# A change to a kernel

A Trainium2 kernel in Tile. Each change is traced through the code before it is run; then its result is given, and at the end why.

## The inputs

From the reference program:

~~~python
D_MODEL = 1024
BATCH = 1
SEQ = 512
DEPTH = 2
GRID_W = 64
CTX_LEN = 256
N_MIXERS = 2
N_A = (DEPTH + 1) // 2
N_B = DEPTH // 2
MLA_HEADS = 8
QK_NOPE = 128
QK_ROPE = 64
V_DIM = 128
QK_DIM = QK_NOPE + QK_ROPE
Q_LORA = 384
KV_LORA = 256
ROPE_THETA = 10000.0
Q_BLOCK = 128
GM_CHUNK = 128
GM_GROUPS = 8
GM_HALF = 2 * D_MODEL
GM_GROUP_DIM = GM_HALF // GM_GROUPS
FFN_HIDDEN = 4 * D_MODEL
N_MOD = 6
EPS = 1e-6
kernel_name = "hybrid_mla_gmlp_prefix_dit"
_drawn_inputs = setup_inputs
def setup_inputs(seed: int = 0) -> dict:
    key = jax.random.key(seed)
    ks = jax.random.split(key, 32)
    D = D_MODEL
    def nrm(k, shape, scale):
        return jax.random.normal(k, shape, jnp.float32) * scale
    def gain(k, shape):
        return 1.0 + 0.05 * jax.random.normal(k, shape, jnp.float32)
    return {
        "x": nrm(ks[0], (BATCH, SEQ, D), 1.0),
        "c": nrm(ks[1], (BATCH, D), 1.0),
        "ctx": nrm(ks[2], (BATCH, CTX_LEN, D), 1.0),
        "c_ctx": nrm(ks[3], (D,), 1.0),
        "ada_w": nrm(ks[4], (DEPTH, D, N_MOD * D), 0.5 * D ** -0.5),
        "ada_b": nrm(ks[5], (DEPTH, N_MOD * D), 0.01),
        "norm_mix_g": gain(ks[6], (DEPTH, D)),
        "norm_ffn_g": gain(ks[7], (DEPTH, D)),
        "mla_wq_a": nrm(ks[8], (N_A, D, Q_LORA), D ** -0.5),
        "mla_q_a_norm": gain(ks[9], (N_A, Q_LORA)),
        "mla_wq_b": nrm(ks[10], (N_A, Q_LORA, MLA_HEADS * QK_DIM), Q_LORA ** -0.5),
        "mla_wkv_a": nrm(ks[11], (N_A, D, KV_LORA + QK_ROPE), D ** -0.5),
        "mla_kv_a_norm": gain(ks[12], (N_A, KV_LORA)),
        "mla_wkv_b": nrm(ks[13], (N_A, KV_LORA, MLA_HEADS * (QK_NOPE + V_DIM)), KV_LORA ** -0.5),
        "mla_q_norm": gain(ks[14], (N_A, QK_DIM)),
        "mla_k_norm": gain(ks[15], (N_A, QK_DIM)),
        "mla_wo": nrm(ks[16], (N_A, MLA_HEADS * V_DIM, D), (MLA_HEADS * V_DIM) ** -0.5),
        "gm_w_in": nrm(ks[17], (N_B, D, 2 * GM_HALF), D ** -0.5),
        "gm_ln_g": gain(ks[18], (N_B, GM_HALF)),
        "gm_ln_b": nrm(ks[19], (N_B, GM_HALF), 0.02),
        "gm_ws": nrm(ks[20], (N_B, GM_GROUPS, GM_CHUNK, GM_CHUNK), GM_CHUNK ** -0.5),
        "gm_bs": gain(ks[21], (N_B, GM_GROUPS, GM_CHUNK)),
        "gm_w_out": nrm(ks[22], (N_B, GM_HALF, D), GM_HALF ** -0.5),
        "ffn_w1": nrm(ks[23], (DEPTH, D, FFN_HIDDEN), D ** -0.5),
        "ffn_w2": nrm(ks[24], (DEPTH, FFN_HIDDEN, D), FFN_HIDDEN ** -0.5),
    }
def setup_inputs(seed=0):
    import zlib
    import numpy as np
    out = dict(_drawn_inputs(seed))
    spreads = {}
    factors = {'ctx': 5.172,
     'norm_mix_g': 3.273,
     'mla_q_a_norm': 8.0,
     'mla_kv_a_norm': 8.0,
     'mla_q_norm': 8.0,
     'mla_k_norm': 8.0,
     'gm_ln_g': 5.787,
     'gm_ln_b': 25.782,
     'gm_bs': 5.685,
     'norm_ffn_g': 4.388}
    for name, (base, spread) in spreads.items():
        noise = np.random.default_rng([zlib.crc32(name.encode()), seed]).standard_normal(out[name].shape)
        drawn = base * np.exp(spread * noise) if base else spread * noise
        out[name] = __import__('jax').numpy.asarray(drawn.astype(out[name].dtype))
    for name, factor in factors.items():
        out[name] = (out[name] * factor).astype(out[name].dtype)
    return out
~~~

## The kernel

This version passes the check below. Parts that the changes do not touch are left out, as marked.

~~~python
from contextlib import ExitStack, contextmanager
from types import SimpleNamespace
import concourse.bass as bass
import concourse.tile as tile
from concourse import mybir
from concourse.masks import make_identity
from concourse._compat import with_exitstack
F32 = mybir.dt.float32
F32R = mybir.dt.float32r
BF16 = mybir.dt.bfloat16
AF = mybir.ActivationFunctionType
ALU = mybir.AluOpType
AX = mybir.AxisListType
P = 128
D = 1024
KT = D // P
SEQ = 512
CTX = 256
TOK = CTX + SEQ
NT = TOK // P
NL = SEQ // P
HEADS = 8
NOPE = 128
ROPE = 64
QK = NOPE + ROPE
QL = 384
KVL = 256
EPS = 1e-6
NP, WP = 1, 14
SP = 1, 255, 255
QD, KV = 2, 2
GT = 1, 5, 1, 5
XA, UB, NB, WA = 4, 3, (2, 2), 3
OL = 300
TICK, TICKN = 8, 2
OPN = [(1, 1, 1, 1), (0, 1, 1, 2), (0, 0, 4)]
PM, PS, PT, OB, BG, RB, DIRECT = 2, 1, 3, 4, 400, 4, 0
@with_exitstack
def hybrid_dit_kernel(
    ctx: ExitStack, tc: tile.TileContext,
    x, c, cx, c_ctx, ada_w, ada_b, norm_mix_g, norm_ffn_g,
    wq_a, q_a_norm, wq_b, wkv_a, kv_a_norm, wkv_b, q_norm, k_norm, wo,
    gm_w_in, gm_ln_g, gm_ln_b, gm_ws, gm_bs, gm_w_out, ffn_w1, ffn_w2,
    rope_cos, rope_sin, out,
):
    nc = tc.nc
    PE, ACT, DVE, POOL = nc.tensor, nc.scalar, nc.vector, nc.gpsimd
    SBUF, PSUM = bass.MemoryType.SB, bass.MemoryType.PSUM
    def pool(stack, name, bufs=1, space=SBUF, side="left"):
        return stack.enter_context(tc.tile_pool(name=name, bufs=bufs, space=space, side=side, reuse_waits="tile"))
    @contextmanager
    def later(offset):
        with tc.high_priority(offset=-offset):
            yield
    per = pool(ctx, "per")
    raws = pool(ctx, "raws")
    def split(src, hi, lo, scale=None, eng=DVE):
        if scale is None:
            ACT.copy(out=hi, in_=src)
            eng.tensor_tensor(out=lo, in0=src, in1=hi.bitcast(F32), op=ALU.subtract)
        else:
            ACT.activation(out=hi, in_=src, func=AF.Copy, scale=scale)
            DVE.scalar_tensor_tensor(out=lo, in0=src, scalar=scale, in1=hi.bitcast(F32),
                                     op0=ALU.mult, op1=ALU.subtract)
    def mm3(o, wh, wl, mh, ml, start, stop):
        PE.matmul(o, lhsT=wh, rhs=mh, start=start, stop=False)
        PE.matmul(o, lhsT=wh, rhs=ml, start=False, stop=False)
        PE.matmul(o, lhsT=wl, rhs=mh, start=False, stop=stop)
    class Weights:
        def __init__(self, wp, size, n):
            self.wp, self.size, self.n = wp, size, n
        def load(self, w, k0, nk, c0, n, name):
            r = raws.tile([P, D], F32, tag="wr", bufs=RB, name=name + "r")
            r = r[:, :nk * n].rearrange("p (k n) -> p k n", k=nk)
            nc.sync.dma_start(out=r, in_=w[k0 * P:(k0 + nk) * P, c0:c0 + n].rearrange("(k p) n -> p k n", p=P))
            return r
        def __call__(self, w, k0, nk, c0, n, name, eng=DVE, after=()):
            bg_state["calls"] = bg_state.get("calls", 0) + 1
            for _ in range(TICKN if bg_state["calls"] > TICK else 0):
                tick()
            r = self.load(w, k0, nk, c0, n, name)
            hi = self.wp.tile([P, self.size], F32R, tag="wh", bufs=self.n, name=name + "h")
            lo = self.wp.tile([P, self.size], F32R, tag="wl", bufs=self.n, name=name + "l")
            hi = hi[:, :nk * n].rearrange("p (k n) -> p k n", k=nk)
            lo = lo[:, :nk * n].rearrange("p (k n) -> p k n", k=nk)
            with ExitStack() as es:
                for ins in after:
                    es.enter_context(tc.issue_after(ins))
                split(r, hi, lo, eng=eng)
            return hi, lo
    ident = per.tile([P, P], F32, name="ident")
    make_identity(nc, ident)
    ones = per.tile([P, P], F32, name="ones")
    POOL.memset(ones, 1.0)
    mhalf = per.tile([P, 16], F32, name="mhalf")
    POOL.memset(mhalf, -0.5)
    def rsq(o, in_, scale, eps, tmp):
        DVE.tensor_scalar(out=tmp, in0=in_, scalar1=scale, scalar2=eps, op0=ALU.mult, op1=ALU.add)
        POOL.tensor_tensor(out=o, in0=tmp, in1=mhalf[:, :o.shape[-1]], op=ALU.pow)
    xT = per.tile([P, KT, SEQ], F32, name="xT")
    cols = per.tile([P, 87], F32, name="cols")
    adab = per.tile([P, 96], F32, name="adab")
    mod = per.tile([P, 2, 6, KT], F32, name="mod")
    sil = per.tile([P, KT, 2], F32, name="sil")
    c4 = per.tile([P, KT, 4], F32R, name="c4")
    sel = per.tile([4, 2], F32, name="sel")
    am = per.tile([P, KT, 2], F32, name="am")
    bm = per.tile([P, KT, 2], F32, name="bm")
    gqk = per.tile([P, 1], F32, name="gqk")
    rb0 = per.tile([P, SEQ // 2], F32, name="rb0")
    nst = per.tile([P, 2, 2, 2, 2, 2], F32, name="nst")
    G_MIX, G_FFN, G_QA, G_KVA, G_LN, B_LN = 16, 32, 48, 51, 55, 71
    DVE.tensor_tensor(out=sel, in0=ident[:4, 0:2], in1=ident[:4, 2:4], op=ALU.add)
    bg_state = {}
    def ada_steps():
        order = [(0, 2), (0, 3), (0, 4), (0, 5), (1, 0), (1, 1), (1, 2), (1, 3), (1, 4), (1, 5)]
        for l, ch in order:
            acc = bg_state["sb"].tile([P, D], F32, tag="ada_acc", bufs=1, name=f"acc{l}{ch}")
            for k in range(KT):
                r = bg_state["sb"].tile([P, D], F32, tag="ada_r", bufs=2, name=f"adr{l}{ch}{k}")
                nc.gpsimd.dma_start(out=r, in_=ada_w[l][k * P:(k + 1) * P, ch * D:(ch + 1) * D])
                if l == 1:
                    if k == 0:
                        DVE.tensor_scalar(out=acc, in0=r, scalar1=sil[:, 0, 0:1], scalar2=None, op0=ALU.mult)
                    else:
                        DVE.scalar_tensor_tensor(out=acc, in0=r, scalar=sil[:, k, 0:1], in1=acc, op0=ALU.mult, op1=ALU.add)
                else:
                    for hf in (slice(0, D // 2), slice(D // 2, D)):
                        POOL.tensor_tensor(out=(acc if k == 0 else r)[:, hf], in0=r[:, hf],
                                           in1=sil[:, k, 0:1].to_broadcast([P, D // 2]), op=ALU.mult)
                        if k:
                            POOL.tensor_tensor(out=acc[:, hf], in0=acc[:, hf], in1=r[:, hf], op=ALU.add)
                if k < KT - 1:
                    yield
            o = bg_state["pt"](f"adr_o{l}{ch}")
            for b in range(KT):
                PE.matmul(o[:, b:b + 1], lhsT=acc[:, b * P:(b + 1) * P], rhs=ones[:, :1], start=True, stop=True)
            i = (l * 6 + ch) * KT
            DVE.tensor_tensor(out=mod[:, l, ch, :], in0=o[:, :KT], in1=adab[:, i:i + KT], op=ALU.add)
            if ch in (1, 4):
                g = (G_MIX if ch == 1 else G_FFN) + l * KT
                DVE.scalar_tensor_tensor(out=mod[:, l, ch, :], in0=mod[:, l, ch, :], scalar=1.0, in1=cols[:, g:g + KT],
                                         op0=ALU.add, op1=ALU.mult)
            yield
    ada = ada_steps()
    bg_state.update(left=80, keep=48)
    def ada_step(n=1):
        for _ in range(n):
            if bg_state["left"] > bg_state["keep"]:
                bg_state["left"] -= 1
                with later(BG):
                    if "after" in bg_state:
                        with tc.issue_after(bg_state["after"]):
                            next(ada)
                    else:
                        next(ada)
    def tick():
        if bg_state.get("tick"):
            ada_step()
    att = ExitStack()
    ap_ = pool(att, "att")
    ckv_h = ap_.tile([P, 2, TOK], F32R, name="ckv_h")
    ckv_l = ap_.tile([P, 2, TOK], F32R, name="ckv_l")
    cq_h = ap_.tile([P, 3, SEQ], F32R, name="cq_h")
    cq_l = ap_.tile([P, 3, SEQ], F32R, name="cq_l")
    rh = ap_.tile([P, TOK], F32R, name="rh")
    rl = ap_.tile([ROPE, TOK], F32R, name="rl")
    epk = ap_.tile([P, NT], F32, name="epk")
    cosT = ap_.tile([P, NT, ROPE], F32, name="cosT")
    sinT = ap_.tile([P, NT, ROPE], F32, name="sinT")
    gq_b = ap_.tile([P, ROPE], F32, name="gq_b")
    gk_b = ap_.tile([P, ROPE], F32, name="gk_b")
    junk = ap_.tile([P, 384], BF16, name="junk")
    def rope(eng, o, v, n, rep, tmp, t0):
        def tab(T):
            return T[:, t0:t0 + n, :].unsqueeze(2).to_broadcast([P, n, rep, ROPE])
        eng.tensor_tensor(out=o, in0=v, in1=tab(cosT), op=ALU.mult)
        for a in range(4):
            b = a ^ 1
            eng.tensor_tensor(out=tmp[:, :, :, a * 16:a * 16 + 16], in0=v[:, :, :, b * 16:b * 16 + 16],
                              in1=tab(sinT)[:, :, :, a * 16:a * 16 + 16], op=ALU.mult)
        eng.tensor_tensor(out=o, in0=o, in1=tmp, op=ALU.add)
    at = SimpleNamespace()
    Ks, Vs, Qs, Os = {}, {}, {}, {}
    HALF_T = SEQ // 2
    rkd = pool(ctx, "rkd", space=bass.MemoryType.DRAM).tile([HEADS, TOK], F32, name="rkd")
    def kv_proj(h):
        wh, wl = at.W(wkv_b, 0, 2, h * 256, 256, f"wkb{h}")
        vh = at.hp.tile([P, NT, P], F32R, tag="vh", bufs=3, name=f"vh{h}")
        vl = at.hp.tile([P, NT, P], F32R, tag="vl", bufs=3, name=f"vl{h}")
        kh = at.hp.tile([P, TOK], F32R, tag="kh", bufs=2, name=f"kh{h}")
        kl = at.hp.tile([P, TOK], F32R, tag="kl", bufs=2, name=f"kl{h}")
        rk = at.hp.tile([P, TOK], F32, tag="rk", bufs=2, name=f"rk{h}")
        Ks[h], Vs[h] = (kh, kl, rk), (vh, vl)
        st = at.hp.tile([P, 3, NT], F32, tag="st", bufs=2, name=f"st{h}")
        T = None
        for u in range(3):
# ... lines 198 to 203 left out
            kn = at.hp.tile([P, 2, NOPE], F32, tag="kn", bufs=2, name=f"kn{h}{u}")
# ... lines 205 to 208 left out
            if u != 1:
                T = at.pt(f"kt{h}{u}")
# ... lines 211 to 217 left out
        DVE.scalar_tensor_tensor(out=st[:, 1, :], in0=st[:, 0, :], scalar=1.0 / QK, in1=epk, op0=ALU.mult, op1=ALU.add)
        POOL.tensor_tensor(out=st[:, 2, :], in0=st[:, 1, :], in1=mhalf[:, :NT], op=ALU.pow)
# ... lines 220 to 222 left out
    def q_proj(p):
        ws = [at.W(wq_b, k, 1, p * 384, 384, f"wqb{p}{k}") for k in range(3)]
        qh = at.hq.tile([P, 2, SEQ], F32R, tag="qh", bufs=2, name=f"qh{p}")
        ql = at.hq.tile([P, 2, SEQ], F32R, tag="ql", bufs=2, name=f"ql{p}")
        sq = [at.hq.tile([P, SEQ], F32R, tag="sq", bufs=4, name=f"sq{p}{h}") for h in range(2)]
        rq = at.hq.tile([P, NL, 2, 3], F32, tag="rq", bufs=2, name=f"rq{p}")
        Qs[p] = (qh, ql, sq, rq)
        for u in range(2):
            T = at.pt(f"qt{p}{u}").rearrange("p (h n) -> p h n", h=2)
            qg = at.hq.tile([P, 2, 2, ROPE], F32, tag="qg", bufs=1, name=f"qg{p}{u}")
            qp = at.hq.tile([P, 2, 2, ROPE], F32, tag="qp", bufs=1, name=f"qp{p}{u}")
            qtm = at.hq.tile([P, 2, 2, ROPE], F32, tag="qtm", bufs=1, name=f"qtm{p}{u}")
            for j in range(2):
# ... lines 236 to 242 left out
                qn = at.hq.tile([P, 2, NOPE], F32, tag="qn", bufs=2, name=f"qn{p}{t}")
# ... lines 244 to 253 left out
            qs = at.hq.tile([P, 2, 2, 2, ROPE], F32R, tag="qs", bufs=1, name=f"qs{p}{u}")
            split(qp, qs[:, :, :, 0, :], qs[:, :, :, 1, :])
            T = at.pt(f"qrt{p}{u}")
# ... lines 257 to 262 left out
            us = slice(2 * u, 2 * u + 2)
            DVE.tensor_scalar(out=rq[:, us, :, 1], in0=rq[:, us, :, 0], scalar1=QK * EPS, scalar2=None, op0=ALU.add)
            POOL.tensor_tensor(out=rq[:, us, :, 2], in0=rq[:, us, :, 1],
                               in1=mhalf[:, :4].rearrange("p (t h) -> p t h", h=2), op=ALU.pow)
            yield
    def drain(g, n=100):
        for _ in range(n):
            if next(g, "end") == "end":
                break
    nka = KVL + ROPE
    with ExitStack() as ini_stack:
        ini = pool(ini_stack, "ini")
        ps = pool(ini_stack, "ps0", space=PSUM)
        bst_ = ExitStack()
        inb = pool(bst_, "inb", side="right")
        W = Weights(inb, 1024, 4)
        def pt(name):
            return ps.tile([P, 512], F32, tag="t", bufs=2, name=name)
        def pa(name):
            return ps.tile([P, 512], F32, tag="a", bufs=6, name=name)
        crow = inb.tile([16, P], F32, name="crow")
        nc.sync.dma_start(out=crow[0:8, :], in_=c.rearrange("l (k p) -> (l k) p", p=P))
        nc.sync.dma_start(out=crow[8:16, :], in_=c_ctx.rearrange("(k p) -> k p", p=P))
        rows = inb.tile([71, P], F32, name="rows")
        r0 = 0
        for v in (norm_mix_g, norm_ffn_g, q_a_norm, kv_a_norm,
                  q_norm[:, :NOPE], k_norm[:, :NOPE], gm_ln_g, gm_ln_b):
            vv = v.rearrange("l (k p) -> (l k) p", p=P) if v.shape[1] > P else v
            n = vv.shape[0]
            nc.scalar.dma_start(out=rows[r0:r0 + n, :], in_=vv)
            r0 += n
        arows = inb.tile([96, P], F32, name="arows")
        nc.scalar.dma_start(out=arows, in_=ada_b.rearrange("l (k p) -> (l k) p", p=P))
        t0 = pt("t_c")
        PE.transpose(t0[:, :16], crow, ident[:16, :16])
        ACT.activation(out=sil.rearrange("p k j -> p j k"), in_=t0[:, :16].rearrange("p (j k) -> p j k", j=2), func=AF.Silu)
        split(sil, c4[:, :, 0:2], c4[:, :, 2:4])
        t1 = pt("t_cols")
        PE.transpose(t1[:, 16:87], rows, ident[:71, :71])
        DVE.tensor_copy(out=cols[:, 16:87], in_=t1[:, 16:87])
        t2 = pt("t_adab")
        PE.transpose(t2[:, :96], arows, ident[:96, :96])
        DVE.tensor_copy(out=adab, in_=t2[:, :96])
        DVE.tensor_tensor(out=gqk, in0=cols[:, 53:54], in1=cols[:, 54:55], op=ALU.mult)
        hh = [ini.tile([P, SEQ], F32R, name=f"hh{k}") for k in range(KT)]
        hl = [ini.tile([P, SEQ], F32R, name=f"hl{k}") for k in range(KT)]
        rsb = inb.tile([P, TOK], F32, name="rsb")
        xcT = inb.tile([P, KT, CTX], F32, name="xcT")
        def ada_quarter(q):
# ... lines 312 to 320 left out
            else:
                row = inb.tile([4, 2, 256], F32, name="adrow", bufs=2)
# ... lines 323 to 338 left out
            def bc(x):
                return x.unsqueeze(2).to_broadcast([P, 2, 2])
# ... lines 341 to 344 left out
        with ExitStack() as xstack:
            xp = pool(xstack, "xp")
            xn = [xp.tile([P, D], F32, name=f"xn{t}") for t in range(NT)]
# ... lines 348 to 352 left out
            ss6 = inb.tile([P, NT], F32, name="ss6")
            rs6 = inb.tile([P, NT], F32, name="rs6")
            rst = inb.tile([P, NT], F32, name="rst")
            for t in range(NT):
                xj = inb.tile([P, D], BF16, tag="xa", bufs=2, name=f"xj{t}")
# ... lines 358 to 373 left out
        rp = [pa("rp0"), pa("rp1")]
# ... lines 375 to 377 left out
        DVE.tensor_copy(out=rsb[:, :CTX], in_=rp[0][:, :CTX])
        DVE.tensor_copy(out=rsb[:, CTX:], in_=rp[1])
        def make_h(k):
            xa = inb.tile([P, TOK], F32, tag="xa", bufs=2, name=f"xa{k}")
            ch = inb.tile([P, CTX], F32R, name="ch", bufs=2)
            cl = inb.tile([P, CTX], F32R, name="cl", bufs=2)
            for j, src, sl, o_h, o_l in ((1, xcT[:, k, :], slice(0, CTX), ch, cl),
                                         (0, xT[:, k, :], slice(CTX, TOK), hh[k], hl[k])):
                A, B = am[:, k, j:j + 1], bm[:, k, j:j + 1]
                DVE.scalar_tensor_tensor(out=xa[:, sl], in0=src, scalar=A, in1=rsb[:, sl], op0=ALU.mult, op1=ALU.mult)
                ACT.activation(out=o_h, in_=xa[:, sl], func=AF.Identity, bias=B)
                DVE.scalar_tensor_tensor(out=o_l, in0=xa[:, sl], scalar=B, in1=o_h.bitcast(F32),
                                         op0=ALU.add, op1=ALU.subtract)
            return ch, cl
        kva = None
        for k in range(KT):
# ... lines 394 to 400 left out
            for t in range(NT):
                a_h, a_l = (ch, cl) if t < 2 else (hh[k], hl[k])
                s = bass.ts(t if t < 2 else t - 2, P)
                mm3(kva[t][:, :nka], a_h[:, s], a_l[:, s], wkh[:, k % 2, :], wkl[:, k % 2, :], k == 0, k == KT - 1)
        wqp = pool(ini_stack, "wqp")
        wqa_h = wqp.tile([P, KT, QL], F32R, name="wqa_h")
        wqa_l = wqp.tile([P, KT, QL], F32R, name="wqa_l")
        for k in range(0, KT, 2):
            r = W.load(wq_a, k, 2, 0, QL, f"wqa{k}")
            split(r, wqa_h[:, k:k + 2, :], wqa_l[:, k:k + 2, :], eng=POOL if SP[2] >> k & 1 else DVE)
        nc.sync.dma_start(out=cosT, in_=rope_cos.rearrange("(t p) r -> p t r", p=P))
        nc.sync.dma_start(out=sinT, in_=rope_sin.rearrange("(t p) r -> p t r", p=P))
        nc.sync.dma_start(out=gq_b, in_=q_norm[:, NOPE:].to_broadcast([P, ROPE]))
        nc.sync.dma_start(out=gk_b, in_=k_norm[:, NOPE:].to_broadcast([P, ROPE]))
        bst_.close()
        hst = ExitStack()
        hp = pool(hst, "hp", side="right")
        W = Weights(hp, 512, WA)
        at.hp, at.W, at.pt, at.pm = hp, W, pt, pa
        kg = hp.tile([P, NT, ROPE], F32, tag="th", bufs=2, name="kg")
        kpe = hp.tile([P, NT, 2, ROPE], F32, tag="rk", bufs=2, name="kpe")
        for t in range(NT):
            st = ini.tile([P, 4], F32, name="kst", bufs=4)
            ACT.activation(out=junk[:, :KVL], in_=kva[t][:, :KVL], func=AF.Square, accum_out=st[:, 0:1])
            ACT.activation(out=junk[:, :ROPE], in_=kva[t][:, KVL:nka], func=AF.Square, accum_out=st[:, 1:2])
            rsq(st[:, 2:3], st[:, 0:1], 1.0 / KVL, EPS, st[:, 3:4])
            DVE.tensor_scalar(out=epk[:, t:t + 1], in0=st[:, 1:2], scalar1=1.0 / QK, scalar2=EPS, op0=ALU.mult, op1=ALU.add)
            ck = wqp.tile([P, QL], F32, tag="ck", name="ck", bufs=3)[:, :KVL]
            DVE.tensor_scalar(out=ck, in0=kva[t][:, :KVL], scalar1=st[:, 2:3], scalar2=None, op0=ALU.mult)
            DVE.tensor_tensor(out=kg[:, t, :], in0=kva[t][:, KVL:nka], in1=gk_b, op=ALU.mult)
            o = pt(f"ckt{t}")
            for j in range(2):
                PE.transpose(o[:, j * P:(j + 1) * P], ck[:, j * P:(j + 1) * P], ident)
            for j in range(2):
                s = slice(t * P, (t + 1) * P)
                split(o[:, j * P:(j + 1) * P], ckv_h[:, j, s], ckv_l[:, j, s], cols[:, G_KVA + j:G_KVA + j + 1])
        cqs = {}
        def latent_q(t):
            o = pa(f"cqt{t}")
            for j in range(3):
                PE.transpose(o[:, j * P:(j + 1) * P], cqs[t][:, j * P:(j + 1) * P], ident)
            for j in range(3):
                s = slice(t * P, (t + 1) * P)
                split(o[:, j * P:(j + 1) * P], cq_h[:, j, s], cq_l[:, j, s], cols[:, G_QA + j:G_QA + j + 1])
        kv0 = kv_proj(0)
        for t in range(NL):
# ... lines 447 to 452 left out
            st = ini.tile([P, 4], F32, name="qst", bufs=4)
            ACT.activation(out=junk[:, :QL], in_=o[:, :QL], func=AF.Square, accum_out=st[:, 0:1])
            rsq(st[:, 2:3], st[:, 0:1], 1.0 / QL, EPS, st[:, 3:4])
            cqs[t] = wqp.tile([P, QL], F32, tag="ck", name="cq", bufs=3)
            DVE.tensor_scalar(out=cqs[t], in0=o[:, :QL], scalar1=st[:, 2:3], scalar2=None, op0=ALU.mult)
        for t in range(NL - QD, NL):
            if t >= KV:
                drain(kv0, 1)
            latent_q(t)
        ktmp = hp.tile([P, NT, ROPE], F32, tag="th", bufs=2, name="ktmp")
        rope(DVE, kpe[:, :, 0:1, :], kg.unsqueeze(2), NT, 1, ktmp.unsqueeze(2), 0)
        DVE.tensor_copy(out=kpe[:, :, 1, :], in_=kpe[:, :, 0, :])
        for u in range(2):
            o = pt(f"krt{u}")
            for j in range(3):
                PE.transpose(o[:, j * P:(j + 1) * P], kpe[:, 3 * u + j, :, :].rearrange("p a r -> p (a r)"), ident)
            s = slice(u * 384, (u + 1) * 384)
            ACT.copy(out=rh[:, s], in_=o[:, :384])
            DVE.tensor_tensor(out=rl[:, s], in0=o[:ROPE, :384], in1=rh[:ROPE, s].bitcast(F32), op=ALU.subtract)
        drain(kv0);
    class Norm:
        def __init__(self, l, ch, sb, name, eng=None):
            self.eng, self.hi, self.lo = eng, {}, {}
            self.l, self.ch, self.sb, self.name = l, ch, sb, name
            self.acc, self.st, self.rb, self.h = [None, None], [None, None], [None, None], []
        def work(self, i, name):
            return per.tile([P, HALF_T], F32, tag=("nacc", "nsq")[i], bufs=NB[i], name=name)
        def add(self, k, half):
            name = self.name
            src = xT[:, k, half * HALF_T:(half + 1) * HALF_T]
            if self.acc[half] is None:
                self.acc[half] = self.work(0, f"{name}acc{half}")
                ACT.activation(out=self.acc[half], in_=src, func=AF.Square)
            else:
                q = self.work(1, f"{name}q{half}{k}")
                ACT.activation(out=q, in_=src, func=AF.Square)
                (self.eng or DVE).tensor_tensor(out=self.acc[half], in0=self.acc[half], in1=q, op=ALU.add)
        def stats(self, half, pt):
            sp = pt(f"{self.name}ss{half}")
            for t in range(2):
                PE.matmul(sp[:, t:t + 1], lhsT=self.acc[half][:, t * P:(t + 1) * P], rhs=ones[:, :1], start=True, stop=True)
            self.st[half] = nst[:, self.l, self.ch // 3, half]
            rsq(self.st[half][:, 1, :], sp[:, :2], 1.0 / D, EPS, self.st[half][:, 0, :])
        def spread(self, half, pt):
            self.rb[half] = pt(f"{self.name}rb{half}")[:, :HALF_T]
            for t in range(2):
                PE.matmul(self.rb[half][:, t * P:(t + 1) * P], lhsT=self.st[half][:, 1, t:t + 1].to_broadcast([P, P]),
                          rhs=ident, start=True, stop=True)
        def apply(self, half, pt):
            sb, name, l, ch = self.sb, self.name, self.l, self.ch
            if not self.h:
                self.h = [(sb.tile([P, SEQ], F32R, tag="hh", bufs=KT, name=f"{name}hh{k}"),
                           sb.tile([P, SEQ], F32R, tag="hl", bufs=KT, name=f"{name}hl{k}")) for k in range(KT)]
# ... lines 506 to 508 left out
            for k in range(KT):
                A, B = mod[:, l, ch + 1, k:k + 1], mod[:, l, ch, k:k + 1]
                xa = sb.tile([P, HALF_T], F32, tag="xa", bufs=XA, name=f"{name}xa{half}{k}")
                h_h, h_l = self.h[k]
                DVE.scalar_tensor_tensor(out=xa, in0=xT[:, k, s], scalar=A, in1=self.rb[half], op0=ALU.mult, op1=ALU.mult)
                self.hi[half, k] = ACT.activation(out=h_h[:, s], in_=xa, func=AF.Identity, bias=B).ins
                ins = DVE.scalar_tensor_tensor(out=h_l[:, s], in0=xa, scalar=B, in1=h_h[:, s].bitcast(F32),
                                               op0=ALU.add, op1=ALU.subtract)
                self.lo[half, k] = ins.ins
    def halves():
        return [(i, slice(i * HALF_T, (i + 1) * HALF_T)) for i in range(2)]
    def residual(l, ch, d, o, s):
        DVE.scalar_tensor_tensor(out=xT[:, d, s], in0=o, scalar=mod[:, l, ch, d:d + 1], in1=xT[:, d, s],
                                 op0=ALU.mult, op1=ALU.add)
    with hst as st_:
        hq = pool(st_, "hq")
        ps = pool(st_, "ps1", space=PSUM)
        def pt(name):
            return ps.tile([P, 512], F32, tag="t", bufs=PT, name=name)
        bg_state.update(pt=pt, sb=hp)
        def pm(name):
            return ps.tile([P, 512], F32, tag="m", bufs=PM, name=name)
        at.hq, at.pt, at.pm = hq, pt, pm
        Pr = {}
        def scores(h, half):
# ... lines 534 to 537 left out
            for t in (2 * half, 2 * half + 1):
                s = slice(t * P, (t + 1) * P)
                S = ps.tile([P, 2, 512], F32, tag="s", bufs=PS, name=f"s{h}{t}")
                ops = [(qh[:, i, s], kh), (qh[:, i, s], kl), (ql[:, i, s], kh), (sq[i][:, s], rh), (sq[i][:ROPE, s], rl)]
                for m, (a, b) in enumerate(ops):
                    for n in range(2):
                        PE.matmul(S[:, n, :384], lhsT=a, rhs=b[:, n * 384:(n + 1) * 384], start=m == 0, stop=m == 4)
                sm = hq.tile([P, 4], F32, tag="sm", bufs=4, name=f"sm{h}{t}")
                rq = rq_[:, t, i, 2:3]
                e = hq.tile([P, 2, 384], F32, tag="p", bufs=4, name=f"p{h}{t}")
                DVE.tensor_tensor_reduce(out=e, in0=S[:, :, :384], in1=rk, op0=ALU.mult, op1=ALU.max, scale=rq,
                                         scalar=-3.0e38, accum_out=sm[:, 0:1])
                DVE.tensor_scalar(out=sm[:, 1:2], in0=sm[:, 0:1], scalar1=-1.0, scalar2=None, op0=ALU.mult)
# ... lines 551 to 554 left out
        def values(h, half):
            vh, vl = Vs[h]
            if half == 0:
                Os[h] = (hq.tile([P, SEQ], F32R, tag="oh", bufs=OB, name=f"oh{h}"),
                         hq.tile([P, SEQ], F32R, tag="ol", bufs=OB, name=f"ol{h}"))
            O = ps.tile([P, 512], F32, tag="o", bufs=1, name=f"o{h}{half}")[:, :HALF_T]
            for jp in range(3):
                T = pt(f"pt{h}{half}{jp}").rearrange("p (j q) -> p j q", j=2)
                for j in range(2):
                    for q in range(2):
                        PE.transpose(T[:, j, q * P:(q + 1) * P], Pr[h, 2 * half + q][:, (2 * jp + j) * P:(2 * jp + j + 1) * P], ident)
                th = hp.tile([P, 2, HALF_T], F32R, tag="th", bufs=2, name=f"th{h}{half}{jp}")
                tl = hp.tile([P, 2, HALF_T], F32R, tag="tl", bufs=2, name=f"tl{h}{half}{jp}")
                split(T, th, tl)
                for j in range(2):
                    jj = 2 * jp + j
                    mm3(O, vh[:, jj, :], vl[:, jj, :], th[:, j, :], tl[:, j, :], jj == 0, jj == NT - 1)
            s = slice(half * HALF_T, (half + 1) * HALF_T)
            split(O, Os[h][0][:, s], Os[h][1][:, s])
        def out_proj(p):
            for dq in range(4):
                with later(OL):
                    wh, wl = W(wo, 2 * p, 2, dq * 256, 256, f"wo{p}{dq}")
                    for d in range(2):
                        o = pm(f"wo{p}{dq}{d}")
                        for h in range(2):
                            s = slice(d * P, (d + 1) * P)
                            mm3(o, wh[:, h, s], wl[:, h, s], *Os[2 * p + h], h == 0, h == 1)
                        residual(0, 2, 2 * dq + d, o, slice(0, SEQ))
                yield
        n0 = Norm(0, 3, hq, "n0", POOL if NP & 1 else DVE)
        def out_last(p, half):
            s_ = slice(half * HALF_T, (half + 1) * HALF_T)
            for dq in range(4):
                wh, wl = W(wo, 2 * p, 2, dq * 256, 256, f"wo{p}{dq}{half}")
                for d in range(2):
                    o = pm(f"wo{p}{dq}{d}{half}")[:, :HALF_T]
                    for h in range(2):
                        s = slice(d * P, (d + 1) * P)
                        mm3(o, wh[:, h, s], wl[:, h, s], Os[2 * p + h][0][:, s_], Os[2 * p + h][1][:, s_], h == 0, h == 1)
                    residual(0, 2, 2 * dq + d, o, s_)
                    n0.add(2 * dq + d, half)
# ... lines 597 to 607 left out
        for i, (h, half) in enumerate(steps):
            if i + 1 < len(steps):
                scores(*steps[i + 1])
            values(h, half)
            ada_step(2)
            for g, n in fill.get((h, half), []):
                drain(g, n)
            if i == len(steps) - 2:
                out_last(3, 0)
        n0.stats(0, pt)
        n0.spread(0, pt)
        ACT.copy(out=rb0, in_=n0.rb[0])
        n0.rb[0] = rb0
        out_last(3, 1)
        ada_step(32 - (80 - bg_state["left"]))
    att.close()
    def up(W, pu, w, c0, hs, name, evac, split_tokens=False, gate=None):
        nb = 4 if split_tokens else 2
        ws = [[W(w, 4 * i, 4, c0 + j * 256, 256, f"{name}w{j}{i}", POOL if split_tokens and WP >> (2 * j + i) & 1 else DVE,
                 [] if gate is None or GT[2 * j + i] < 0 else [x[0, GT[2 * j + i]] for x in (gate.hi, gate.lo)])
               for i in range(2)] for j in range(nb // 2)]
        for i, s in (halves() if split_tokens else [(None, slice(0, SEQ))]):
            for b in range(nb):
                o = pu(f"{name}u{b}{i}")[:, :s.stop - s.start]
                for k in range(KT):
                    wh, wl = ws[b // 2][k // 4]
                    c = slice(b % 2 * P, (b % 2 + 1) * P)
                    mm3(o, wh[:, k % 4, c], wl[:, k % 4, c], hs[k][0][:, s], hs[k][1][:, s], k == 0, k == KT - 1)
                evac(b, o, s)
    def down(W, pd, w, k0, hid, l, ch, name, norm=None, done=None, pt=None):
        nk = len(hid)
        def piece(d2):
            return [W(w, k0 + 4 * i, min(4, nk - 4 * i), d2 * 256, 256, f"{name}w{d2}{i}") for i in range((nk + 3) // 4)]
        def block(ws, d, s, i):
            o = pd(f"{name}o{d}{i}")[:, :s.stop - s.start]
            for k in range(nk):
                wh, wl = ws[k // 4]
                c = slice(d % 2 * P, (d % 2 + 1) * P)
                mm3(o, wh[:, k % 4, c], wl[:, k % 4, c], hid[k][0][:, s], hid[k][1][:, s], k == 0, k == nk - 1)
            residual(l, ch, d, o, s)
        if norm is None and done is None:
            for d2 in range(KT // 2):
                ws = piece(d2)
                for b in range(2):
                    block(ws, 2 * d2 + b, slice(0, SEQ), 0)
            return
        pieces = [piece(d2) for d2 in range(KT // 2)]
        for i, s in halves():
            for d in range(KT):
                block(pieces[d // 2], d, s, i)
                if norm is not None:
                    norm.add(d, i)
                if done is not None and d % 2:
                    done(d - 1, i)
            if norm is not None:
                norm.stats(i, pt)
                norm.apply(i, pt)
    def ffn(l, hids, hs, norm, done, gate=None):
        for cch in range(4):
            hid = [None] * KT
            def evac_at(j0):
                def evac(b, o, s):
                    i = j0 + b
                    n = s.stop - s.start
                    f = wsp.tile([P, SEQ], F32, tag="act", bufs=2, name=f"f{l}a{cch}{i}{s.start}")[:, :n]
                    if hid[i] is None:
                        hp_, n_ = hids[cch % len(hids)]
                        hid[i] = (hp_.tile([P, SEQ], F32R, tag="uh", bufs=n_, name=f"f{l}uh{cch}{i}"),
                                  hp_.tile([P, SEQ], F32R, tag="ul", bufs=n_, name=f"f{l}ul{cch}{i}"))
                    ACT.activation(out=f, in_=o, func=AF.Relu)
                    DVE.tensor_tensor(out=f, in0=f, in1=f, op=ALU.mult)
                    split(f, hid[i][0][:, s], hid[i][1][:, s])
                return evac
            j = 0
            while j < KT:
                sp = cch == 0 and j == 0
                up(W, pu, ffn_w1[l], cch * D + j * P, hs, f"f{l}u{cch}{j}", evac_at(j), split_tokens=sp, gate=gate if sp else None)
                j += 4 if sp else 2
            if cch < 3:
                down(W, pd, ffn_w2[l], cch * KT, hid, l, 5, f"f{l}d{cch}")
            else:
                down(W, pd, ffn_w2[l], cch * KT, hid[:4], l, 5, f"f{l}d{cch}a")
                down(W, pd, ffn_w2[l], cch * KT + 4, hid[4:], l, 5, f"f{l}d{cch}b", norm() if norm else None, done, pt)
# ... lines 691 to 694 left out
    W = Weights(wsp, D, 5)
    def pu(name):
        return psf.tile([P, 512], F32, tag="u", bufs=3, name=name)
    def pd(name):
        return psf.tile([P, 512], F32, tag="d", bufs=3, name=name)
    def pt(name):
        return psf.tile([P, 512], F32, tag="t", bufs=2, name=name)
    vst = ExitStack()
    vp = pool(vst, "vp", side="right")
    with ExitStack() as st_:
        lp = pool(st_, "lpf0")
        bg_state.update(sb=lp, pt=pt)
        n0.sb = hpool
        n0.apply(0, pt)
        n0.stats(1, pt)
        n0.apply(1, pt)
        bg_state.update(tick=True, keep=0, calls=0, after=n0.lo[1, KT - 1])
        n1 = []
        def norm1():
            n1.append(Norm(1, 0, hpool, "n1"))
            return n1[0]
        ffn(0, [(lp, 10)], n0.h, norm1, None, n0)
    with ExitStack() as st_:
        HALF = 2 * D
        G = 8
        lp = pool(st_, "lpg")
        hs = n1[0].h
        v = vp.tile([P, NL, HALF], F32, name="v")
        bst = lp.tile([P, NL, 4, 6], F32, name="bst")
        mv = lp.tile([P, NL, 4], F32, name="mv")
        for q in range(4):
            ws = [W(gm_w_in, 2 * k2, 2, HALF + q * 512, 512, f"gv{q}{k2}") for k2 in range(4)]
            for ts in ((0, 1), (2, 3)) if q == 0 else ((0, 1, 2, 3),):
                acc = {t: (pu if t < 2 else pd)(f"v{q}{t}") for t in ts}
                for k in range(KT):
                    wh, wl = ws[k // 2]
# ... lines 731 to 737 left out
        wsT_h = lp.tile([P, G, P], F32R, name="wsT_h")
        wsT_l = lp.tile([P, G, P], F32R, name="wsT_l")
        rsw = lp.tile([P, G, P], F32, name="rsw")
        bsb = lp.tile([P, G, P], F32, name="bsb")
        nc.scalar.dma_start(out=bsb.rearrange("p g q -> p (g q)"),
                            in_=gm_bs.rearrange("g p -> (g p)").unsqueeze(0).to_broadcast([P, G * P]))
        for g4 in range(2):
# ... lines 745 to 748 left out
            wsf = wsp.tile([P, 4, P], F32, tag="act", bufs=2, name=f"wsf{g4}")
# ... lines 750 to 756 left out
        def gate_in(j):
            def evac(b, o, s):
                u = lp.tile([P, SEQ], F32, tag="u", bufs=UB, name=f"u{j}{b}")
                ACT.activation(out=u, in_=o, func=AF.Gelu)
                us[2 * j + b] = u
            up(W, pu, gm_w_in, j * 256, hs, f"gu{j}", evac)
        def mix(ct):
            g = ct // 2
            vh = lp.tile([P, NL, P], F32R, tag="vh", bufs=2, name=f"gvh{ct}")
            vl = lp.tile([P, NL, P], F32R, tag="vl", bufs=2, name=f"gvl{ct}")
# ... lines 767 to 770 left out
            b2 = lp.tile([P, P], F32, tag="b2", bufs=2, name=f"b2{ct}")
            DVE.scalar_tensor_tensor(out=b2, in0=rsw[:, g, :], scalar=cols[:, B_LN + ct:B_LN + ct + 1],
                                     in1=bsb[:, g, :], op0=ALU.mult, op1=ALU.add)
            m = wsp.tile([P, SEQ], F32, tag="act", bufs=2, name=f"gm{ct}")
# ... lines 775 to 778 left out
            hids[ct] = (lp.tile([P, SEQ], F32R, tag="uh", bufs=6, name=f"guh{ct}"),
                        lp.tile([P, SEQ], F32R, tag="ul", bufs=6, name=f"gul{ct}"))
# ... lines 781 to 787 left out
        for j in range(8):
            mix(2 * j)
            mix(2 * j + 1)
            if j < 7:
                gate_in(j + 1)
            if j % 2 and j < 7:
                cch = j // 2
                down(W, pd, gm_w_out, cch * 4, [hids[4 * cch + i] for i in range(4)], 1, 2, f"gd{cch}")
        vst.close()
        hst = ExitStack()
        fp = pool(hst, "lpf1", side="right")
        n2 = Norm(1, 3, hpool, "n2")
        down(W, pd, gm_w_out, 12, [hids[12 + i] for i in range(4)], 1, 2, "gd3", n2, pt=pt)
    with hst as st_:
        lp = pool(st_, "lpf2")
        def finish(d, half):
            o = pt(f"out{d}{half}")
            for t in range(2):
                for b in range(2):
                    c = (2 * half + t) * P
                    PE.transpose(o[:, (2 * t + b) * P:(2 * t + b + 1) * P], xT[:, d + b, c:c + P], ident)
            f = lp.tile([P, 2, 2 * P], F32, tag="of", bufs=3, name=f"of{d}{half}")
            ACT.copy(out=f.rearrange("p t n -> p (t n)"), in_=o)
            nc.sync.dma_start(out=out[0, half * HALF_T:(half + 1) * HALF_T, d * P:(d + 2) * P]
                              .rearrange("(t p) n -> p t n", p=P), in_=f)
        ffn(1, [(fp, KT), (lp, KT)], n2.h, None, finish)
    nxt.close()
_INS = ['x', 'c', 'ctx', 'c_ctx', 'ada_w', 'ada_b', 'norm_mix_g', 'norm_ffn_g',
# ... lines 816 to 818 left out
_LEAD = {'mla_wq_a', 'mla_wq_b', 'mla_wkv_a', 'mla_wkv_b', 'mla_wo', 'gm_w_in', 'gm_ws', 'gm_bs', 'gm_w_out'}
_OUTS = [((1, 512, 1024), 'float32')]
def _rope_tables():
    import numpy as np
    rows = SEQ // 64
    row = np.repeat(np.arange(rows, dtype=np.float32), 64)
    col = np.tile(np.arange(64, dtype=np.float32), rows)
    half = ROPE // 2
# ... lines 827 to 833 left out
def kernel(**inputs):
# ... lines 835 to 844 left out
    for name, a in named:
        arrays[f"in_{name}_dram"] = a
        ap = nc.dram_tensor(f"in_{name}_dram", a.shape, _mybir.dt.from_np(a.dtype), kind="ExternalInput").ap()
        args.append(ap[0] if name in _LEAD else ap)
    for i, (shape, dtype) in enumerate(_OUTS):
        dt = _mybir.dt.from_np(_np.dtype(dtype))
        args.append(nc.dram_tensor(f"out_{i}_dram", shape, dt, kind="ExternalOutput").ap())
# ... lines 852 to 856 left out
~~~

## The check

Each version is built for the chip and then run in the instruction-level simulator with its race detector on. The run must end, and the outputs must be finite and agree with the reference within bounds. A version can fail by a data race, a semaphore race, a deadlock, NaN or inf, wrong values, a read of memory that it has not written, or a refusal by the build. The simulator fills memory that was never written with NaN and refuses most reads of bytes that still belong to an earlier tile. Tile gives a tile its slot at its first write; tiles of one tag take their slots in the order in which the code first writes them, while other ready work may be reordered; a deadlock over slots is found when the kernel is built.

## Change 1, to the kernel above

~~~diff
--- before.py
+++ after.py
@@ -27,12 +27,16 @@
 KVL = 256
 EPS = 1e-6
 NP, WP = 1, 14
-SP = 1, 255, 255
+SP = 2, 255, 255
 QD, KV = 2, 2
+BGN = 3
+AR = 2, 3
+WN, RA = 4, 0
+ORD = 1
 GT = 1, 5, 1, 5
-XA, UB, NB, WA = 4, 3, (2, 2), 3
+XA, UB, NB, WA = 4, 3, (1, 2), 3
 OL = 300
-TICK, TICKN = 8, 2
+TICK, TICKN = 0, 2
 OPN = [(1, 1, 1, 1), (0, 1, 1, 2), (0, 0, 4)]
 PM, PS, PT, OB, BG, RB, DIRECT = 2, 1, 3, 4, 400, 4, 0
 @with_exitstack
@@ -67,12 +71,20 @@
         PE.matmul(o, lhsT=wh, rhs=ml, start=False, stop=False)
         PE.matmul(o, lhsT=wl, rhs=mh, start=False, stop=stop)
     class Weights:
-        def __init__(self, wp, size, n):
+        def __init__(self, wp, size, n, rp=None, rb=0):
             self.wp, self.size, self.n = wp, size, n
+            self.rp, self.rb, self.count = rp, rb, -1
         def load(self, w, k0, nk, c0, n, name):
-            r = raws.tile([P, D], F32, tag="wr", bufs=RB, name=name + "r")
+            self.count += 1
+            rp, rb = (self.rp, self.rb) if self.count % (self.rb + RB) >= RB else (raws, RB)
+            r = rp.tile([P, D], F32, tag="wr", bufs=rb, name=name + "r")
             r = r[:, :nk * n].rearrange("p (k n) -> p k n", k=nk)
-            nc.sync.dma_start(out=r, in_=w[k0 * P:(k0 + nk) * P, c0:c0 + n].rearrange("(k p) n -> p k n", p=P))
+            with ExitStack() as es:
+                if ORD and bg_state.get("load"):
+                    es.enter_context(tc.issue_after(bg_state["load"]))
+                ins = nc.sync.dma_start(out=r, in_=w[k0 * P:(k0 + nk) * P, c0:c0 + n].rearrange("(k p) n -> p k n", p=P))
+                if bg_state.get("order"):
+                    bg_state["load"] = ins.ins
             return r
         def __call__(self, w, k0, nk, c0, n, name, eng=DVE, after=()):
             bg_state["calls"] = bg_state.get("calls", 0) + 1
@@ -97,6 +109,13 @@
     def rsq(o, in_, scale, eps, tmp):
         DVE.tensor_scalar(out=tmp, in0=in_, scalar1=scale, scalar2=eps, op0=ALU.mult, op1=ALU.add)
         POOL.tensor_tensor(out=o, in0=tmp, in1=mhalf[:, :o.shape[-1]], op=ALU.pow)
+    sel32 = per.tile([P, 4, 32], F32, name="sel32")
+    POOL.tensor_tensor(out=sel32[:, 0], in0=ident[:, 0:32], in1=ident[:, 32:64], op=ALU.add)
+    for q in (2, 3):
+        POOL.tensor_tensor(out=sel32[:, 0], in0=sel32[:, 0], in1=ident[:, 32 * q:32 * q + 32], op=ALU.add)
+    for q in (1, 2, 3):
+        POOL.tensor_copy(out=sel32[:, q], in_=sel32[:, 0])
+    sel32 = sel32.rearrange("p q j -> p (q j)")
     xT = per.tile([P, KT, SEQ], F32, name="xT")
     cols = per.tile([P, 87], F32, name="cols")
     adab = per.tile([P, 96], F32, name="adab")
@@ -114,12 +133,13 @@
     bg_state = {}
     def ada_steps():
         order = [(0, 2), (0, 3), (0, 4), (0, 5), (1, 0), (1, 1), (1, 2), (1, 3), (1, 4), (1, 5)]
-        for l, ch in order:
+        for n, (l, ch) in enumerate(order):
+            fast = n >= BGN
             acc = bg_state["sb"].tile([P, D], F32, tag="ada_acc", bufs=1, name=f"acc{l}{ch}")
             for k in range(KT):
-                r = bg_state["sb"].tile([P, D], F32, tag="ada_r", bufs=2, name=f"adr{l}{ch}{k}")
+                r = bg_state["sb"].tile([P, D], F32, tag="ada_r", bufs=AR[fast], name=f"adr{l}{ch}{k}")
                 nc.gpsimd.dma_start(out=r, in_=ada_w[l][k * P:(k + 1) * P, ch * D:(ch + 1) * D])
-                if l == 1:
+                if fast:
                     if k == 0:
                         DVE.tensor_scalar(out=acc, in0=r, scalar1=sil[:, 0, 0:1], scalar2=None, op0=ALU.mult)
                     else:
@@ -132,18 +152,28 @@
                             POOL.tensor_tensor(out=acc[:, hf], in0=acc[:, hf], in1=r[:, hf], op=ALU.add)
                 if k < KT - 1:
                     yield
+            i = (l * 6 + ch) * KT
             o = bg_state["pt"](f"adr_o{l}{ch}")
-            for b in range(KT):
-                PE.matmul(o[:, b:b + 1], lhsT=acc[:, b * P:(b + 1) * P], rhs=ones[:, :1], start=True, stop=True)
-            i = (l * 6 + ch) * KT
-            DVE.tensor_tensor(out=mod[:, l, ch, :], in0=o[:, :KT], in1=adab[:, i:i + KT], op=ALU.add)
+            if fast:
+                r = bg_state["sb"].tile([P, D], F32, tag="ada_r", bufs=AR[fast], name=f"adr{l}{ch}t")
+                red = per.tile([P, 32], F32, tag="red", bufs=2, name=f"red{l}{ch}")
+                DVE.transpose(out=r, in_=acc)
+                DVE.tensor_reduce(out=red, in_=r.rearrange("p (b j) -> p b j", j=32), axis=AX.X, op=ALU.add)
+                PE.matmul(o[:, :32], lhsT=sel32, rhs=red, start=True, stop=True)
+                for q in range(4):
+                    s = slice(32 * q, 32 * q + 32)
+                    DVE.tensor_tensor(out=mod[s, l, ch, :], in0=o[s, q:32:4], in1=adab[s, i:i + KT], op=ALU.add)
+            else:
+                for b in range(KT):
+                    PE.matmul(o[:, b:b + 1], lhsT=acc[:, b * P:(b + 1) * P], rhs=ones[:, :1], start=True, stop=True)
+                DVE.tensor_tensor(out=mod[:, l, ch, :], in0=o[:, :KT], in1=adab[:, i:i + KT], op=ALU.add)
             if ch in (1, 4):
                 g = (G_MIX if ch == 1 else G_FFN) + l * KT
                 DVE.scalar_tensor_tensor(out=mod[:, l, ch, :], in0=mod[:, l, ch, :], scalar=1.0, in1=cols[:, g:g + KT],
                                          op0=ALU.add, op1=ALU.mult)
             yield
     ada = ada_steps()
-    bg_state.update(left=80, keep=48)
+    bg_state.update(left=80, keep=80 - 8 * BGN)
     def ada_step(n=1):
         for _ in range(n):
             if bg_state["left"] > bg_state["keep"]:
@@ -275,7 +305,8 @@
         ps = pool(ini_stack, "ps0", space=PSUM)
         bst_ = ExitStack()
         inb = pool(bst_, "inb", side="right")
-        W = Weights(inb, 1024, 4)
+        W = Weights(inb, 1024, WN, inb, RA)
+        bg_state["order"] = True
         def pt(name):
             return ps.tile([P, 512], F32, tag="t", bufs=2, name=name)
         def pa(name):
@@ -289,10 +320,10 @@
                   q_norm[:, :NOPE], k_norm[:, :NOPE], gm_ln_g, gm_ln_b):
             vv = v.rearrange("l (k p) -> (l k) p", p=P) if v.shape[1] > P else v
             n = vv.shape[0]
-            nc.scalar.dma_start(out=rows[r0:r0 + n, :], in_=vv)
+            nc.gpsimd.dma_start(out=rows[r0:r0 + n, :], in_=vv)
             r0 += n
         arows = inb.tile([96, P], F32, name="arows")
-        nc.scalar.dma_start(out=arows, in_=ada_b.rearrange("l (k p) -> (l k) p", p=P))
+        nc.gpsimd.dma_start(out=arows, in_=ada_b.rearrange("l (k p) -> (l k) p", p=P))
         t0 = pt("t_c")
         PE.transpose(t0[:, :16], crow, ident[:16, :16])
         ACT.activation(out=sil.rearrange("p k j -> p j k"), in_=t0[:, :16].rearrange("p (j k) -> p j k", j=2), func=AF.Silu)
@@ -416,8 +447,9 @@
         hst = ExitStack()
         hp = pool(hst, "hp", side="right")
         W = Weights(hp, 512, WA)
+        bg_state["order"] = False
         at.hp, at.W, at.pt, at.pm = hp, W, pt, pa
-        kg = hp.tile([P, NT, ROPE], F32, tag="th", bufs=2, name="kg")
+        kg = hp.tile([P, NT, ROPE], F32, tag="vh", bufs=3, name="kg")
         kpe = hp.tile([P, NT, 2, ROPE], F32, tag="rk", bufs=2, name="kpe")
         for t in range(NT):
             st = ini.tile([P, 4], F32, name="kst", bufs=4)
@@ -459,7 +491,7 @@
             if t >= KV:
                 drain(kv0, 1)
             latent_q(t)
-        ktmp = hp.tile([P, NT, ROPE], F32, tag="th", bufs=2, name="ktmp")
+        ktmp = hp.tile([P, NT, ROPE], F32, tag="vl", bufs=3, name="ktmp")
         rope(DVE, kpe[:, :, 0:1, :], kg.unsqueeze(2), NT, 1, ktmp.unsqueeze(2), 0)
         DVE.tensor_copy(out=kpe[:, :, 1, :], in_=kpe[:, :, 0, :])
         for u in range(2):
@@ -522,10 +554,11 @@
                                  op0=ALU.mult, op1=ALU.add)
     with hst as st_:
         hq = pool(st_, "hq")
+        hv = pool(st_, "hv", side="right")
         ps = pool(st_, "ps1", space=PSUM)
         def pt(name):
             return ps.tile([P, 512], F32, tag="t", bufs=PT, name=name)
-        bg_state.update(pt=pt, sb=hp)
+        bg_state.update(pt=pt, sb=hv)
         def pm(name):
             return ps.tile([P, 512], F32, tag="m", bufs=PM, name=name)
         at.hq, at.pt, at.pm = hq, pt, pm
@@ -544,7 +577,7 @@
                         PE.matmul(S[:, n, :384], lhsT=a, rhs=b[:, n * 384:(n + 1) * 384], start=m == 0, stop=m == 4)
                 sm = hq.tile([P, 4], F32, tag="sm", bufs=4, name=f"sm{h}{t}")
                 rq = rq_[:, t, i, 2:3]
-                e = hq.tile([P, 2, 384], F32, tag="p", bufs=4, name=f"p{h}{t}")
+                e = hq.tile([P, 2, 384], F32, tag="p", bufs=5, name=f"p{h}{t}")
                 DVE.tensor_tensor_reduce(out=e, in0=S[:, :, :384], in1=rk, op0=ALU.mult, op1=ALU.max, scale=rq,
                                          scalar=-3.0e38, accum_out=sm[:, 0:1])
                 DVE.tensor_scalar(out=sm[:, 1:2], in0=sm[:, 0:1], scalar1=-1.0, scalar2=None, op0=ALU.mult)
@@ -563,8 +596,8 @@
                 for j in range(2):
                     for q in range(2):
                         PE.transpose(T[:, j, q * P:(q + 1) * P], Pr[h, 2 * half + q][:, (2 * jp + j) * P:(2 * jp + j + 1) * P], ident)
-                th = hp.tile([P, 2, HALF_T], F32R, tag="th", bufs=2, name=f"th{h}{half}{jp}")
-                tl = hp.tile([P, 2, HALF_T], F32R, tag="tl", bufs=2, name=f"tl{h}{half}{jp}")
+                th = hv.tile([P, 2, HALF_T], F32R, tag="th", bufs=2, name=f"th{h}{half}{jp}")
+                tl = hv.tile([P, 2, HALF_T], F32R, tag="tl", bufs=2, name=f"tl{h}{half}{jp}")
                 split(T, th, tl)
                 for j in range(2):
                     jj = 2 * jp + j
@@ -619,7 +652,7 @@
         ACT.copy(out=rb0, in_=n0.rb[0])
         n0.rb[0] = rb0
         out_last(3, 1)
-        ada_step(32 - (80 - bg_state["left"]))
+        ada_step(8 * BGN - (80 - bg_state["left"]))
     att.close()
     def up(W, pu, w, c0, hs, name, evac, split_tokens=False, gate=None):
         nb = 4 if split_tokens else 2
~~~

### Trace

1. The hunks in order.
   - Constants: `SP[0]` 1→2; new `BGN=3`, `AR=(2,3)`, `WN=4`, `RA=0`, `ORD=1`; `NB[0]` 2→1 (tag `nacc`); `TICK` 8→0.
   - `Weights`: an optional second raw pool and a chain of issue edges between weight loads.
   - `sel32`: a new [128,128] tile in `per`, built on POOL.
   - `ada_steps`: `fast = n >= BGN` replaces `l == 1`; `ada_r` depth; a new tail with a DVE transpose, a reduce, one matmul and four quadrant adds; new tag `red`.
   - `keep` 48→56.
   - `W` in ini and the `order` flag; `rows` and `arows` loads moved from ACT to POOL.
   - `kg` moves to tag `vh`, `ktmp` to tag `vl`.
   - New right-side pool `hv` holds `th`, `tl`, `ada_acc`, `ada_r`; tag `p` 4→5.
   - The final `ada_step` count uses `8 * BGN`.

2. Raw weight tiles. `self.count % (self.rb + RB) >= RB` with `rb=0` is `count % 4 >= 4`, never true, for counts 0, 1, 7 or any other. Every load stays on `(raws, RB)`, so `rp=None` is never dereferenced. Closed by that expression.

3. Can the load chain deadlock? Load 0 finds no `"load"` and stores `ins.ins`; load 1 is traced under `issue_after` of load 0, and so on. After `bg_state["order"] = False` the stored load stays fixed and later loads point to it. Load 4 needs the slot of load 0, freed by load 0's `split`, which is traced before load 4. Every printed edge points to an earlier trace position. The edges carry no data order; the `raws` slot releases still supply the waits. No cycle is found here.

4. `nacc` with one buffer: are both halves of a Norm live together? n0: `out_last(3, 0)` fills `acc[0]`; `n0.stats(0, pt)` reads it; only then does `out_last(3, 1)` first write `acc[1]`. That is read by `n0.stats(1, pt)` before `ffn(0, ...)` creates n1. In `down`, half 0 does its `norm.add` calls and `norm.stats(i, pt)` before half 1's first add. The single slot is always last read, in code, before its next writer. No wait points backwards.

5. Who fills `mod[:, 0, 5]` now? In attention `left` goes 80→56 and stops at `keep = 80 - 24 = 56`: three channels, (0,2), (0,3), (0,4). The sixteen head halves request 32 steps, more than the 24 that the cap allows; the closing call is `24 - 24 = 0`. `n0.apply` reads channels 3 and 4, both traced. Then `keep=0, calls=0`, and with `TICK=0` each weight call makes two steps. `ffn(0)` begins with a split `up` of four calls, eight steps, which finishes (0,5) including its `mod` write. The first `residual(l, ch, ...)` with channel 5 is in the `down` after that. Closed by `TICK, TICKN = 0, 2`; with the old 8 the count would also have mattered, but it is not what runs.

6. The remaining six channels need 48 steps, 24 more calls. `ffn(0)` makes 32 calls in its ups and 32 in its downs, 64 in all, so all channels end at call 28. n1 reads (1,0) and (1,1) at the end of `ffn(0)`, after their writes. The generator never runs once `lpf0` closes. Attention stops after three whole channels and each channel takes `acc` at its own first step, so no channel straddles `hv` and `lpf0`.

7. `ada_r` depth: `hv` sees only `n < 3`, so 2; `lpf0` sees only `n >= 3`, so 3. No tag has two depths. The tail tile `...t` takes a slot after the eighth `r`; earlier slots are freed by the accumulates before it. In a fast channel `acc`, one buffer, is freed by `DVE.transpose`, traced before the next channel's first write.

8. Does the new reduction give the right sum in the right place? Suppose the transpose works per 32×32 block, as the Trainium skill states in "VectorE: DVE Perf Modes". Then `r[32p+i, 32b+j] = acc[32p+j, 32b+i]`. Reducing over j gives `red[32p+i, b]`, the quadrant sum of column 32b+i. `sel32[k, 32q+j]` is 1 when k mod 32 is j: the first add joins ident columns 0:32 and 32:64, the loop adds 64:96 and 96:128, and three copies follow. So `o[32q+j, b]` is the full sum of column 32b+j. `mod` at partition 32q+j, column kt, needs column 128kt+32q+j, hence b = 4kt+q. `o[s, q:32:4]` yields q, q+4, ..., q+28: eight values, in order. For q=3, kt=7, b=31 and column 1023. Correct.

9. Operand legality of the tail. The transpose is SBUF to SBUF, 128 by 1024, both divisible by 32; the skill does not say that fp32 is excluded. The matmul is fp32 by fp32, 32 columns, inside one bank. Each quadrant add has one PSUM input and `adab`, both starting at partition 32q like the output, so its two inputs share a quadrant. All 128 partitions of `mod` are covered by q = 0..3, after which `in0=mod[:, l, ch, :]` for channels 1 and 4 reads only written bytes.

10. `sel32` producers: POOL reads `ident` and writes `sel32[:, 0]` in place, then copies. The accesses go through tiles, so the chain is tracked. POOL touches no PSUM here. The moved `rows` and `arows` loads are plain copies without cast or transpose, legal on the POOL queue; PE's transposes still wait on those tiles.

11. `kg` in `vh` (three slots, 1536 B in 3072 B): `kg` holds one, `vh0` another, and `kg` ends at `rope`. `ktmp` in `vl` is first written after `vl0` can have been (two `drain(kv0, 1)` steps) and ends in the same `rope`. Three slots leave one free while `drain(kv0)` finishes head 0. The body of `kv_proj` is partly left out, but no printed holder needs a fourth slot.

12. `hv` opens on `st_` after `hp` on the right side and closes before it; `hq` is on the left above `att`. `bst_` was closed earlier. `th` and `tl` keep two buffers each. The nesting is last in, first out.

13. Attention space, bytes per partition, padded to 32. `per`: 1600 + 16384 + 2656 + `red` 256 + `nacc` 1024 + `nsq` 2048 = 23968. `raws` 16384. `att` 35104. `hp`: 12288 + 18432 + 12288 + 6144 + 192 + 2048 = 51392. `hv`: 8192 + 4096 + 8192 = 20480. `hq`: 16384 + 8192 + 192 + 3072 + 2048 + 2048 + 128 + 15360 + 16384 = 63808. Total 211136. The Trainium skill's SBUF page gives about 208 KiB usable, 212992. It fits by about 1,700 on the printed tiles.

14. First FFN space: `per` and `raws` 40352; `wsp` 40960 + 4096; `hpool` 32768 + 4096; `lpf0` 40960 + 4096 + 12288; `vp` 32768. Total 212384, which fits by about 450. The gMLP block: 40352 + 45056 + 36864 + 32768 + `lpg` 56768 = 211808, smaller. The third `ada_r` buffer is paid for by the lost `nacc` buffer.

15. `SP[0]` is read only in left-out lines. The one printed use, `SP[2] >> k & 1`, is an engine mask for a split; the effect of entry 0 is not shown.

16. Nothing traced breaks order, slots or values. The riskiest new access is the strided PSUM read of the fast tail, closed by `in0=o[s, q:32:4]` against b = 4kt+q. The residual risks are the margin of about 450 bytes in the first FFN and the build's acceptance of the fp32 DVE transpose. The forecast is a pass.

Verdict before the run: it passes the check (chance of passing: 83 in 100).

### Result

The version passed the check.

## Why change 1 passed

A near version read memory that it had not written, or went out of bounds:

~~~text
RuntimeError: Attempt to read data for sbuf tensor mod_80 (id: 13) accessed memory that's uninitialized
~~~

From that version to this one:

~~~diff
--- before.py
+++ after.py
@@ -37,5 +37,5 @@
 XA, UB, NB, WA = 4, 3, (1, 2), 3
 OL = 300
-TICK, TICKN = 8, 1
+TICK, TICKN = 0, 2
 OPN = [(1, 1, 1, 1), (0, 1, 1, 2), (0, 0, 4)]
 PM, PS, PT, OB, BG, RB, DIRECT = 2, 1, 3, 4, 400, 4, 0
@@ -46,5 +46,5 @@
     wq_a, q_a_norm, wq_b, wkv_a, kv_a_norm, wkv_b, q_norm, k_norm, wo,
     gm_w_in, gm_ln_g, gm_ln_b, gm_ws, gm_bs, gm_w_out, ffn_w1, ffn_w2,
-    rope_cos, rope_sin, out, dbg=None,
+    rope_cos, rope_sin, out,
 ):
     nc = tc.nc
@@ -57,7 +57,4 @@
         with tc.high_priority(offset=-offset):
             yield
-    def dump(name, ap):
-        if dbg is not None and name in dbg:
-            nc.sync.dma_start(out=dbg[name], in_=ap)
     per = pool(ctx, "per")
     raws = pool(ctx, "raws")
@@ -506,5 +503,4 @@
             DVE.tensor_tensor(out=rl[:, s], in0=o[:ROPE, :384], in1=rh[:ROPE, s].bitcast(F32), op=ALU.subtract)
         drain(kv0);
-    dump("ckv", ckv_h.bitcast(F32)); dump("cq", cq_h.bitcast(F32))
     class Norm:
         def __init__(self, l, ch, sb, name, eng=None):
@@ -658,5 +654,4 @@
         out_last(3, 1)
         ada_step(8 * BGN - (80 - bg_state["left"]))
-    dump("x1", xT)
     att.close()
     def up(W, pu, w, c0, hs, name, evac, split_tokens=False, gate=None):
@@ -753,5 +748,4 @@
             return n1[0]
         ffn(0, [(lp, 10)], n0.h, norm1, None, n0)
-    dump("x2", xT)
     with ExitStack() as st_:
         HALF = 2 * D
@@ -838,5 +832,4 @@
         n2 = Norm(1, 3, hpool, "n2")
         down(W, pd, gm_w_out, 12, [hids[12 + i] for i in range(4)], 1, 2, "gd3", n2, pt=pt)
-    dump("x3", xT)
     with hst as st_:
         lp = pool(st_, "lpf2")
~~~

The change raises `keep` from 48 to `80 - 8 * BGN` = 56, so attention finishes only channels (0,2), (0,3) and (0,4). Channel (0,5) then needs eight background steps inside `ffn(0, ...)`, before the first `residual(l, ch, d, o, s)` with channel 5. That read sits in the first `down`, after ten weight calls: 4 + 2 + 2 in the ups and 2 in the first `piece`.

With `TICK, TICKN = 0, 2` the four calls of the split `up` already make eight steps, and the `mod` write is traced before any channel-5 read. The near version has `TICK, TICKN = 8, 1`: calls 1 to 8 make none, calls 9 and 10 make one each. Two of eight steps are done when `scalar=mod[:, l, ch, d:d + 1]` is traced, so the read has no earlier writer to depend on. The message names `mod_80` as uninitialized; that the reader is this residual is likely, since it names no instruction.

The rule comes from the code, and the message agrees: a tile dependency reaches only writes already traced. The kernel before the change used 8 with 2, which gives four steps by call 10, and was protected by `keep=48`, which finished (0,5) in attention. The removed `dump` calls do nothing while `dbg` is `None`.

The trace in hindsight. The forecast was right. Step 5 decided it: it counted the steps left after attention and found (0,5) complete within the split `up`, noting that the old 8 would have mattered. One statement in step 14 is false: "The third `ada_r` buffer is paid for by the lost `nacc` buffer". An `ada_r` buffer is 4096 bytes and a `nacc` buffer 1024; with `sel32` 512 and `red` 256, the first FFN total grows by 3840, from 208544 to 212384. The sums in steps 13 and 14 recount correctly on the printed tiles, but `wsp` and `hpool` are created in left-out lines. Steps 11 and 15 also leaned on left-out lines. The pass settles the build's doubts: space and the fp32 DVE transpose were accepted. The chip was not run.

To carry over. When a change moves work from one phase into a generator stepped by weight calls, count the steps traced before the first reader of each result, using both the start threshold and the steps per call.
